# A change to a kernel

A Trainium2 kernel in raw Bass. Each change is traced through the code before it is run; then its result is given, and at the end why.

## The inputs

From the reference program:

~~~python
D_MODEL = 1024
BATCH = 1
SEQ = 512
DEPTH = 1
DEC_BATCH = 1
DEC_SEQ = 32
PAST_LEN = 256
CHUNK = 64
D_HGRN = D_MODEL
HGRN_EXPAND = 128
HGRN_HEADS = D_HGRN // HGRN_EXPAND
HGRN_DK = HGRN_EXPAND
HGRN_DV = D_HGRN // HGRN_HEADS
HGRN_BLOCK = CHUNK // 4
D_RWKV = D_MODEL
RWKV_HEAD = 64
RWKV_HEADS = D_RWKV // RWKV_HEAD
DECAY_LORA = max(32, int(round(1.8 * D_RWKV ** 0.5 / 32)) * 32)
ICL_LORA = max(32, int(round(1.8 * D_RWKV ** 0.5 / 32)) * 32)
GATE_LORA = max(32, int(round(0.6 * D_RWKV ** 0.8 / 32)) * 32)
RWKV_GN_EPS = 64e-5
N_RWKV_IN = 3 * D_RWKV + DECAY_LORA + ICL_LORA + GATE_LORA
N_IN = 4 * D_HGRN + N_RWKV_IN + 2 * D_MODEL
N_MEM = 256
X_HEADS = 4
X_HEAD_DIM = D_MODEL // X_HEADS
N_GROUPS = 4
EXPERTS_PER_GROUP = 8
N_EXPERTS = N_GROUPS * EXPERTS_PER_GROUP
TOP_K = 2
D_EXPERT = D_MODEL // 4
NORM_EPS = 1e-6
kernel_name = 'hgrn2_rwkv7_memxattn_hmoe_stream_step'
~~~

The reference program's inputs, by name, type and shape:

~~~text
x_prompt: float32 [1, 512, 1024]
x_sample: float32 [1, 32, 1024]
mem_prompt: float32 [1, 256, 1024]
cache_mem_k: float32 [1, 1, 256, 4, 256]
cache_mem_v: float32 [1, 1, 256, 4, 256]
state_hgrn: float32 [1, 1, 8, 128, 128]
state_rwkv: float32 [1, 1, 16, 64, 64]
state_rwkv_shift: float32 [1, 1, 1, 3360]
norm_mix_g: float32 [1, 1024]
w_in: float32 [1, 1024, 9504]
hgrn_lower_bounds: float32 [2, 1024]
hgrn_norm_g: float32 [1, 128]
rwkv_mu: float32 [1, 3360]
rwkv_w0: float32 [1, 1024]
rwkv_w2: float32 [1, 64, 1024]
rwkv_a0: float32 [1, 1024]
rwkv_a2: float32 [1, 64, 1024]
rwkv_g2: float32 [1, 160, 1024]
rwkv_k_k: float32 [1, 1024]
rwkv_k_a: float32 [1, 1024]
rwkv_r_k: float32 [1, 16, 64]
rwkv_ln_g: float32 [1, 1024]
rwkv_ln_b: float32 [1, 1024]
w_out: float32 [1, 1024, 1024]
norm_x_g: float32 [1, 1024]
norm_mem_g: float32 [1, 1024]
wq_x: float32 [1, 1024, 1024]
wk_x: float32 [1, 1024, 1024]
wv_x: float32 [1, 1024, 1024]
wo_x: float32 [1, 1024, 1024]
norm_ffn_g: float32 [1, 1024]
router_group_w: float32 [1, 1024, 4]
router_group_b: float32 [1, 4]
router_expert_w: float32 [1, 1024, 32]
router_expert_b: float32 [1, 4, 8]
expert_w_gate: float32 [1, 32, 1024, 256]
expert_w_up: float32 [1, 32, 1024, 256]
expert_w_down: float32 [1, 32, 256, 1024]
norm_final_g: float32 [1024]
~~~

## The kernel

This version passes the check below. Parts that the changes do not touch are left out, as marked.

~~~python
from contextlib import ExitStack
# ... lines 2 to 7 stand in the diff
P = 128
D = 1024
FT = D // P
SEQ = 512
DEC = 32
N = SEQ + DEC
HALF = N // 2
CH = 64
NCH = SEQ // CH
BW = 1 + (NCH + 1) * CH + 1
HEADS = 8
DECAY_L, ICL_L, GATE_L = 64, 64, 160
LORA = DECAY_L + ICL_L + GATE_L
N_RWKV = 3 * D + LORA
COL_RWKV = 4 * D
COL_GATES = COL_RWKV + N_RWKV
MEM = 256
XH = 4
XSCALE = (D // XH) ** -0.5
# ... lines 27 to 31 left out
UNIT = 256
TT = 5
BLK = 96
TOP_K = 2
NBLK = -(-((TOP_K * N - EXPERTS) // BLK + EXPERTS) // 2) * 2
NSLOT = NBLK * BLK
MAXB = -(-N // BLK)
U32 = mybir.dt.uint32
I32 = mybir.dt.int32
DECAY = 0.6065306597126334
LN2 = 0.6931471805599453
# ... lines 43 to 58 stand in the diff
        n *= s
    v = flat[:, base:base + n]
    if len(shape) == 2:
        v = v.rearrange("p (a b) -> p a b", a=shape[0])
    if len(shape) == 3:
        v = v.rearrange("p (a b c) -> p a b c", a=shape[0], b=shape[1])
    return v
class Room:
    def __init__(self, flat, n):
        self.flat, self.n, self.at = flat, n, 0
    def take(self, *shape):
        v = shaped(self.flat, self.at, shape)
        n = 1
        for s in shape:
            n *= s
        self.at += n
        assert self.at <= self.n, (self.at, self.n)
        return v
SCR = 12800
def build(nc, I, O):
    with ExitStack() as ctx:
        def sb(name, shape):
            return ctx.enter_context(nc.sbuf_tensor(name, shape, F32))
        S = Sems(nc)
        x_slots = nc.dram_tensor("x_slots", (NSLOT, D), F32, kind="Internal").ap()
# ... lines 84 to 89 stand in the diff
        lora = sb("lora", [P, 3, BW])
        ident = sb("ident", [P, P])
        ones = sb("ones", [P, P])
# ... lines 93 to 95 left out
        ca = sb("ca", [P, P])
        cb = sb("cb", [P, P])
        lbs = sb("lbs", [P, 2, FT])
# ... lines 99 to 104 stand in the diff
        VEC = ["norm_mix_g", "rwkv_w0", "rwkv_a0", "rwkv_k_k", "rwkv_k_a", "rwkv_r_k", "rwkv_ln_g", "rwkv_ln_b",
               "norm_x_g", "norm_mem_g", "norm_ffn_g", "norm_final_g", "lb0", "lb1"]
        NV = len(VEC) * FT
        def col(name, f=None):
            k = VEC.index(name) * FT
            return ca[:, k:k + FT] if f is None else ca[:, k + f:k + f + 1]
        MU, HG, SHIFT, NSH = 0, 27, 28, 27
        def frames(base, a, n, f0=0, f1=FT):
            return arena[:, base + f0:base + f1, bass.ds(a + 1, n)]
        def whole(base):
            return arena[:, base:base + FT, 1:1 + N]
        def over(c, n):
            return c.unsqueeze(2).to_broadcast([P, c.shape[1], n])
        def split_heads(b):
            return b.rearrange("p (a n) -> p a n", a=8)
        def norm_stage(k, src, dst, gain, n, sq):
            parts = [(0, n)] if n <= 512 else [(0, n // 2), (n // 2, n)]
            rs = scale_row[:, 0:n]
            def on_act(act):
                act.activation(sq, src, ACT.Square).then_inc(S[k + "_squares"], 1)
                act.wait_ge(S[k + "_sums"], 1)
                for h, (a, b) in enumerate(parts):
                    act.activation(rs[:, a:b], ps[:, h, 0:b - a], ACT.Sqrt, bias=eps_c, scale=1.0 / D).then_inc(S[k + "_rms"], 1)
            def on_pe(pe):
                pe.wait_ge(S[k + "_squares"], 1)
                for h, (a, b) in enumerate(parts):
                    for f in range(FT):
                        mm = pe.matmul(ps[:, h, 0:b - a], ones[:, :], sq[:, f, a:b], start=(f == 0), stop=(f == FT - 1))
                mm.then_inc(S[k + "_sums"], 1)
            def on_dve(dve):
                dve.wait_ge(S[k + "_rms"], len(parts))
                dve.reciprocal(rs, rs).then_inc(S[k + "_rrms"], 1)
                dve.wait_ge(S[k + "_rrms"], 1)
                for f in range(FT):
                    dve.scalar_tensor_tensor(out=dst[:, f, :], in0=src[:, f, :], scalar=gain(f), in1=rs,
                                             op0=ALU.mult, op1=ALU.mult).then_inc(S[k + "_normed"], 1)
            return on_act, on_pe, on_dve
        used = [0]
        def linear(jobs):
            spans = []
# ... lines 145 to 147 left out
            def on_sp(sp):
                for b0, (kind, w, c0, units, x, dst) in spans:
                    wv = w.rearrange("(k p) n -> p k n", p=P)
                    with sp.Fori(0, units // 2) as i:
                        n = sp.snap(i + (b0 + 1))
                        for s in range(2):
                            sp.wait_ge(S[f"slot{s}_free"], n)
                            sp.dma_start(ring[:, s], wv[:, :, bass.ds(i * (2 * UNIT) + (c0 + s * UNIT), UNIT)]).then_inc(S[f"slot{s}_loaded"], 16)
            def on_pe(pe):
                for b0, (kind, w, c0, units, x, dst) in spans:
                    with pe.Fori(0, units // 2) as i:
                        n = pe.snap(i + (b0 + 1))
                        n16 = pe.snap(i * 16 + (b0 + 1) * 16)
                        for s in range(2):
                            pe.wait_ge(S[f"banks{s}_free"], n)
                            pe.wait_ge(S[f"slot{s}_loaded"], n16)
# ... lines 164 to 168 left out
                            else:
                                for o in range(UNIT // P):
                                    for h in range(2):
                                        for k in range(FT):
                                            mm = pe.matmul(ps[:, 4 * s + 2 * o + h, 0:HALF], ring[:, s, k, o * P:(o + 1) * P],
                                                           arena[:, x + k, 1 + h * HALF:1 + (h + 1) * HALF],
                                                           start=(k == 0), stop=(k == FT - 1))
                            mm.then_inc(S[f"slot{s}_free"], 1)
            def leave(eng, on_dve):
                for b0, (kind, w, c0, units, x, dst) in spans:
                    if (kind == "add") != on_dve:
                        continue
                    with eng.Fori(0, units // 2) as i:
                        n = eng.snap(i + (b0 + 2))
                        for s in range(2):
                            eng.wait_ge(S[f"slot{s}_free"], n)
                            if kind == "rows":
                                last = eng.copy(dst[:, :, bass.ds(i * (2 * UNIT) + s * UNIT, UNIT)], ps[:, 4 * s:4 * s + 2, 0:UNIT])
                            else:
                                for o in range(UNIT // P):
                                    src = ps[:, 4 * s + 2 * o:4 * s + 2 * o + 2, 0:HALF]
                                    to = arena[:, bass.ds(i * 4 + (dst + 2 * s + o), 1), 1:1 + N].rearrange("p o (h n) -> p (o h) n", h=2)
                                    if kind == "keep":
                                        last = eng.copy(to, src)
                                    else:
# ... lines 194 to 199 stand in the diff
            n = P if t < TT - 1 else DEC
            for f0 in (0, 4):
                x_groups.append((x_tok[0:n, t, :], n, f0, arena[:, H + f0:H + f0 + 4, 1 + t * P:1 + t * P + n]))
        with nc.Block() as block:
            @block.sync
            def _(sp):
                sp.dma_start(x_tok[:, 0:4, :], I["x_prompt"][0].rearrange("(t p) d -> p t d", p=P)).then_inc(S["x_in"], 16)
                sp.dma_start(x_tok[0:DEC, 4, :], I["x_sample"][0]).then_inc(S["x_in"], 16)
            @block.scalar
            def _(act):
                for s in range(2):
                    act.sem_inc(S[f"banks{s}_free"], 1)
                for v, name in enumerate(VEC):
                    if name == "rwkv_r_k":
                        src = I[name][0].rearrange("(f a) b -> f (a b)", f=FT)
                    elif name == "norm_final_g":
                        src = I[name].rearrange("(f p) -> f p", f=FT)
                    elif name in ("lb0", "lb1"):
                        src = I["hgrn_lower_bounds"][int(name[2])].rearrange("(f p) -> f p", f=FT)
                    else:
                        src = I[name][0].rearrange("(f p) -> f p", f=FT)
                    act.dma_start(rows_a[v * FT:(v + 1) * FT, :], src).then_inc(S["rows_a_in"], 16)
# ... lines 222 to 224 left out
                for base, src in ((MU, I["rwkv_mu"][0]), (SHIFT, I["state_rwkv_shift"][0, 0, 0])):
                    act.dma_start(rows_b[base:base + full, :], src[0:full * P].rearrange("(f p) -> f p", p=P)).then_inc(S["rows_b_in"], 16)
                    act.dma_start(rows_b[base + full:base + full + 1, 0:rest], src[full * P:N_RWKV].unsqueeze(0)).then_inc(S["rows_b_in"], 16)
                act.dma_start(rows_b[HG:HG + 1, :], I["hgrn_norm_g"]).then_inc(S["rows_b_in"], 16)
                for i, (src, n, f0, dst) in enumerate(x_groups):
                    if i % 2:
                        act.wait_ge(S["x_turned"], i + 1)
                        act.copy(dst, ps[:, i % 8, :].rearrange("p (f n) -> p f n", f=4)[:, :, 0:n]).then_inc(S["x_kept_odd"], 1)
            @block.gpsimd
            def _(pool):
                pool.memset(rows_b[:, :], 0.0).then_inc(S["rows_b_cleared"], 1)
                pool.memset(ident[:, :], 0.0).then_inc(S["ident_zero"], 1)
                pool.memset(ones[:, :], 1.0).then_inc(S["consts"], 1)
                pool.memset(eps_c, EPS).then_inc(S["consts"], 1)
                pool.memset(gn_eps_c, GN_EPS).then_inc(S["consts"], 1)
                pool.memset(kk_c, 15.0 * LN2).then_inc(S["consts"], 1)
                pool.wait_ge(S["ident_zero"], 1)
                pool.affine_select(out=ident[:, :], in_=ident[:, :], compare_op=ALU.not_equal, fill=1.0, base=0,
                                   pattern=[[-1, P]], channel_multiplier=1).then_inc(S["ident_ready"], 1)
            @block.tensor
            def _(pe):
                for s in range(2):
                    pe.sem_inc(S[f"slot{s}_free"], 1)
# ... lines 248 to 257 left out
                pe.transpose(ps[:, 3, 0:NV], rows_a[0:NV, :], ident[0:NV, 0:NV]).then_inc(S["vectors_turned"], 1)
                pe.wait_ge(S["rows_b_in"], 80)
                pe.wait_ge(S["x_kept_even"], 3)
                pe.transpose(ps[:, 4, 0:P], rows_b[:, :], ident[:, :]).then_inc(S["vectors_turned"], 1)
            @block.vector
            def _(dve):
                dve.memset(arena[:, 0:B2, 1 + N:BW], 0.0).then_inc(S["pads"], 1)
                dve.memset(arena[:, 0:B2, 0:1], 0.0).then_inc(S["pads"], 1)
# ... lines 266 to 270 left out
                for i, (src, n, f0, dst) in enumerate(x_groups):
                    if i % 2 == 0:
                        dve.wait_ge(S["x_turned"], i + 1)
                        dve.tensor_copy(dst, ps[:, i % 8, :].rearrange("p (f n) -> p f n", f=4)[:, :, 0:n]).then_inc(S["x_kept_even"], 1)
                dve.wait_ge(S["vectors_turned"], 1)
                dve.tensor_copy(ca[:, 0:NV], ps[:, 3, 0:NV]).then_inc(S["vectors"], 1)
                dve.wait_ge(S["vectors_turned"], 2)
                dve.tensor_copy(cb[:, :], ps[:, 4, 0:P]).then_inc(S["vectors"], 1)
        S.end_stage()
# ... lines 280 to 306 stand in the diff
                act.wait_ge(S["q_silu"], 1)
# ... lines 308 to 320 stand in the diff
                dve.wait_ge(S["lb_ready"], 1)
                dve.tensor_scalar(one_m_lb, lb, -1.0, 1.0, ALU.mult, ALU.add).then_inc(S["lb_ready"], 1)
                dve.wait_ge(S["lb_ready"], 2)
                dve.wait_ge(S["pads2"], 2)
                dve.wait_ge(S["f_sig"], 1)
                for f in range(FT):
                    t = arena[:, B3 + f, 1:1 + N]
                    dve.tensor_scalar(t, t, one_m_lb[:, f:f + 1], lb[:, f:f + 1], ALU.mult, ALU.add).then_inc(S["f_ready"], 1)
                dve.memset(arena[:, B3:B3 + FT, 1 + N:BW], 1.0).then_inc(S["f_ready"], 1)
                dve.wait_ge(S["q_sig"], 1)
                dve.tensor_tensor(whole(B2), whole(B2), sq_all, ALU.mult).then_inc(S["q_silu"], 1)
                dve.wait_ge(S["ga_sig"], 1)
                dve.tensor_tensor(whole(B6), whole(B6), whole(B5), ALU.mult).then_inc(S["gates"], 1)
                dve.wait_ge(S["g_sig"], 1)
                dve.wait_ge(S["gates"], 1)
                dve.scalar_tensor_tensor(out=whole(B5), in0=whole(B6), scalar=cb[:, HG:HG + 1], in1=sq_all, op0=ALU.mult, op1=ALU.mult).then_inc(S["gates"], 1)
        S.end_stage()
        room = Room(scr[:, :], SCR)
# ... lines 339 to 355 left out
        def hgrn_act(act, c, n):
            act.wait_ge(S["h_chunk_done"], n)
            act.activation(g_s, frames(B3, c * CH, CH), ACT.Ln).then_inc(S["h_g"], 1)
            act.copy(v_s, frames(B4, c * CH, CH)).then_inc(S["h_v"], 1)
            act.wait_ge(S["h_b"], n)
            act.activation(eb, b_s, ACT.Exp).then_inc(S["h_eb"], 1)
            act.activation(enb, b_s, ACT.Exp, scale=-1.0).then_inc(S["h_enb"], 1)
            act.wait_ge(S["h_v_turned"], n)
            act.copy(v_tok, bank[2].rearrange("p (a b) -> p a b", a=4)).then_inc(S["h_v_tok"], 1)
            act.wait_ge(S["h_k_turned"], n)
            act.copy(k_tok, bank[1].rearrange("p (a b) -> p a b", a=4)).then_inc(S["h_k_tok"], 1)
# ... lines 367 to 369 left out
            act.activation(o_rs, bank[3].rearrange("p (q a t) -> p q a t", q=2, a=4), ACT.Ln, bias=eps_c, scale=1.0 / P).then_inc(S["h_ln_ms"], 1)
            act.wait_ge(S["h_ln_ms"], n)
            act.activation(o_rs, o_rs, ACT.Exp, scale=-0.5).then_inc(S["h_rs"], 1)
        def hgrn_dve(dve, c, n):
# ... lines 374 to 378 left out
            dve.tensor_tensor(q16, frames(B2, c * CH, CH), eb, ALU.mult).then_inc(S["h_q16"], 1)
# ... lines 380 to 406 left out
        def hgrn_pe(pe, c, n):
# ... lines 408 to 433 left out
            for m in range(2):
# ... lines 435 to 438 left out
                for h in range(HEADS):
                    at = (h // 2) * CH + 32 * m
# ... lines 441 to 444 left out
                for h in range(HEADS):
                    part = slice(64 * (h % 2) + 32 * m, 64 * (h % 2) + 32 * m + 32)
# ... lines 447 to 451 left out
        with nc.Block() as block:
            @block.gpsimd
            def _(pool):
# ... lines 455 to 480 left out
                pool.sem_inc(S["h_chunk_done"], 1)
            @block.sync
            def _(sp):
                heads = "h k v -> k h v"
                sp.wait_ge(S["h_chunk_done"], NCH + 1)
                sp.dma_start(O["hgrn_prompt"][0, 0].rearrange(heads, h=HEADS), state[:, :, :]).then_inc(S["h_state_out"], 16)
                sp.wait_ge(S["h_state_out"], 16)
                sp.dma_start(state[:, :, :], I["state_hgrn"][0, 0].rearrange(heads, h=HEADS)).then_inc(S["h_state_in"], 16)
# ... lines 489 to 495 stand in the diff
                    hgrn_act(act, c, act.snap(c + 1))
                hgrn_act(act, NCH, NCH + 1)
            @block.vector
            def _(dve):
                with dve.Fori(0, NCH) as c:
                    hgrn_dve(dve, c, dve.snap(c + 1))
                dve.wait_ge(S["h_state_in"], 16)
                hgrn_dve(dve, NCH, NCH + 1)
            @block.tensor
            def _(pe):
                with pe.Fori(0, NCH) as c:
                    hgrn_pe(pe, c, pe.snap(c + 1))
# ... lines 508 to 540 stand in the diff
        rroom = Room(ring_flat, 2 * FT * UNIT)
        room = Room(scr[:, :], SCR)
        wa2, g2a, g2b = room.take(D), room.take(D), room.take(D)
        d16low, d16up, offup, strictup, inclup, eye = (room.take(CH) for _ in range(6))
        r_scan = room.take(FT * CH)
        v_d, l_d, l_s, l_a = room.take(FT, CH), room.take(3, CH), room.take(3, CH), room.take(3, CH)
        sa = room.take(2, FT, CH)
        sg_s, a_s = sa[:, 0], sa[:, 1]
# ... lines 549 to 556 left out
        g_raw = hroom.take(FT, CH)
# ... lines 558 to 563 left out
        z_s, u_s = rroom.take(FT, CH), rroom.take(FT, CH)
        a2t2 = hroom.take(2, FT, CH)
        a4, t4, t8, qt, q_inv = (hroom.take(FT, CH) for _ in range(5))
# ... lines 567 to 598 left out
        def rwkv_pool(pool, c, cur, nxt):
# ... lines 600 to 602 left out
            if nxt:
# ... lines 604 to 607 left out
                pool.tensor_tensor(l_d, prev, now, ALU.subtract).then_inc(S["r_ld"], 1)
# ... lines 609 to 612 left out
                pool.tensor_tensor(l_s, l_d, now, ALU.add).then_inc(S["r_l"], 1)
            if cur:
# ... lines 615 to 619 left out
                pool.wait_ge(S["r_g"], n)
                pool.tensor_tensor(gg, g_raw, frames(B6, c * CH, CH), ALU.mult).then_inc(S["r_gg"], 1)
            if nxt:
# ... lines 623 to 627 left out
                pool.tensor_tensor(v_d, prev, now, ALU.subtract).then_inc(S["r_vd"], 1)
# ... lines 629 to 638 left out
        def rwkv_act(act, c, cur, nxt):
            n, m = counts(act, c)
            def keep_bank(cond, done, k, b, to, sem):
                if cond:
                    act.wait_ge(S[done], k)
                    act.copy(to, split_heads(bank[b])).then_inc(S[sem], 1)
            if cur:
                act.wait_ge(S["r_sq2"], n)
# ... lines 647 to 674 stand in the diff
            keep_bank(cur, "r_f2_done", n, 5, f2, "r_f2")
            if nxt:
                act.wait_ge(S["r_b"], m)
                act.activation(iw, rb_s, ACT.Exp, scale=DECAY).then_inc(S["r_iw"], 1)
                if cur:
                    act.wait_ge(S["r_wend"], n)
                act.activation(w_cur, rb_s, ACT.Exp, scale=-DECAY).then_inc(S["r_w"], 1)
            keep_bank(cur, "r_mt_done", n, 7, mt, "r_mt")
            keep_bank(cur, "r_u_done", n, 1, u_s, "r_u")
            keep_bank(cur, "r_o_done", n, 2, o_c, "r_o")
            keep_bank(nxt, "r_rk_ss", m, 7, rk_s, "r_rks")
# ... lines 686 to 688 left out
            keep_bank(nxt, "r_b_turned", m, 6, b_tok, "r_b_tok")
            if cur:
                act.wait_ge(S["r_var"], n)
                act.activation(o_r, split_heads(bank[5]), ACT.Ln, scale=1.0 / 64, bias=gn_eps_c).then_inc(S["r_ln_var"], 1)
                act.wait_ge(S["r_ln_var"], n)
                act.activation(o_r, o_r, ACT.Exp, scale=-0.5).then_inc(S["r_rstd"], 1)
            keep_bank(nxt, "r_k_turned", m, 7, k_tok2, "r_k_tok")
            keep_bank(nxt, "r_v_turned", m, 5, v_tok2, "r_v_tok")
        def rwkv_dve(dve, c, cur, nxt, last):
            n, m = counts(dve, c)
            pad = slice(DEC, CH)
            two = lambda b: ps[:, b:b + 2, :].rearrange("p b (a e t) -> p (b a) e t", a=4, e=2)
            def add_power(k, b):
                dve.wait_ge(S[f"r_q{k}_done"], n)
                dve.wait_ge(S[f"r_qt{k - 1}"], n)
                dve.tensor_tensor(qt, qt, split_heads(bank[b]), ALU.add).then_inc(S[f"r_qt{k}"], 1)
            if nxt:
                r_cur, k_cur = frames_of_next(B2, c), frames_of_next(B3, c)
                dve.tensor_tensor(d_k, frames_of_next(B3, c, 1), k_cur, ALU.subtract).then_inc(S["r_kd"], 1)
                dve.tensor_tensor(d_r, frames_of_next(B2, c, 1), r_cur, ALU.subtract).then_inc(S["r_rd"], 1)
# ... lines 709 to 715 left out
                dve.tensor_tensor(r_s, d_r, r_cur, ALU.add).then_inc(S["r_r"], 1)
                dve.wait_ge(S["r_k"], m)
                dve.tensor_tensor(kk, k_s2, over(col("rwkv_k_k"), CH), ALU.mult).then_inc(S["r_kk0"], 1)
# ... lines 719 to 731 stand in the diff
                dve.tensor_scalar(rn, split_heads(bank[3]), 1e-24, None, ALU.max).then_inc(S["r_ssm"], 1)
            if cur:
                add_power(3, 6)
            if nxt:
                dve.wait_ge(S["r_wlora"], m)
                dve.tensor_tensor(sg_s, split_heads(bank[1]), over(col("rwkv_w0"), CH), ALU.add)
                dve.tensor_tensor(a_s, split_heads(bank[4]), over(col("rwkv_a0"), CH), ALU.add).then_inc(S["r_pre"], 1)
# ... lines 739 to 748 stand in the diff
                    dve.wait_ge(S["r_pad"], 1)
                dve.tensor_tensor_scan(flat2(rb_s), r_scan, flat2(sg_s), 0.0, ALU.mult, ALU.add).then_inc(S["r_b"], 1)
            if cur:
                dve.wait_ge(S["r_f"], n)
                dve.tensor_tensor(y_s, ff[:, 0], pairs(eye), ALU.add).then_inc(S["r_y1"], 1)
            if nxt:
# ... lines 755 to 761 left out
            if nxt:
# ... lines 763 to 766 left out
            if cur:
                dve.wait_ge(S["r_y2"], n)
                dve.wait_ge(S["r_f3_done"], n)
                dve.tensor_tensor(y_s, y_s, split_heads(bank[6]), ALU.add).then_inc(S["r_y"], 1)
            if nxt:
# ... lines 772 to 777 left out
                dve.sem_inc(S["r_kmod"], 1)
# ... lines 779 to 781 left out
            if cur:
                dve.wait_ge(S["r_o_done"], n)
                dve.tensor_tensor(st, st, split_heads(bank[3]), ALU.add).then_inc(S["r_st0"], 1)
# ... lines 785 to 790 left out
            if cur:
                dve.wait_ge(S["r_mean"], n)
                dve.wait_ge(S["r_o"], n)
                dve.scalar_tensor_tensor(out=o_c, in0=split_heads(bank[4]), scalar=-1.0 / 64, in1=o_c, op0=ALU.mult, op1=ALU.add).then_inc(S["r_oc"], 1)
            if nxt:
                dve.wait_ge(S["r_t_done"], m)
                dve.tensor_tensor(t1, split_heads(bank[0]), pairs(d16low), ALU.mult).then_inc(S["r_t1"], 1)
# ... lines 798 to 813 left out
            if cur:
# ... lines 815 to 822 left out
                dve.wait_ge(S["r_gg"], n)
# ... lines 824 to 826 left out
        def rwkv_pe(pe, c, cur, nxt):
# ... lines 828 to 836 left out
            if cur:
                pe.wait_ge(S["r_v_tok"], n)
                pe.sem_inc(S["r_core_begun"], 1)
# ... lines 840 to 874 left out
            if cur:
# ... lines 876 to 882 left out
                mm.then_inc(S["r_z_done"], 1)
# ... lines 884 to 887 left out
            if nxt:
                pe.wait_ge(S["r_la_sg"], m)
# ... lines 890 to 892 left out
                mm.then_inc(S["r_glora"], 1)
            if cur:
                const()
                pe.wait_ge(S["r_qt4"], n)
                turn_heads(pe, 5, qt).then_inc(S["r_q_turned"], 1)
                const()
                pe.wait_ge(S["r_nt"], n)
                pe.wait_ge(S["r_q"], n)
                per_head(pe, 6, nt, q_inv)
                per_head(pe, 7, q_inv, nt).then_inc(S["r_f_done"], 1)
# ... lines 903 to 912 left out
                pe.wait_ge(S["r_z"], n)
                if nxt:
                    pe.wait_ge(S["r_pre"], m)
                pe.wait_ge(S["r_mt"], n)
                per_head(pe, 1, mt, z_s).then_inc(S["r_u_done"], 1)
# ... lines 918 to 925 left out
                if nxt:
                    const()
                    pe.wait_ge(S["r_g"], m)
# ... lines 929 to 976 left out
        with nc.Block() as block:
            @block.gpsimd
            def _(pool):
# ... lines 980 to 1009 left out
                pool.sem_inc(S["r_masks"], 1)
                pool.sem_inc(S["r_chunk_done"], 1)
# ... lines 1012 to 1018 left out
            def _(sp):
# ... lines 1020 to 1024 left out
                for (r0, _), name in zip(ends, ("shift_prompt", "shift_sample")):
                    out = O[name][0, 0, 0]
                    sp.dma_start(out[0:full * P].rearrange("(f p) -> f p", p=P), shift_rows[r0:r0 + full, :]).then_inc(S["r_shift_out"], 16)
                    sp.dma_start(out[full * P:N_RWKV].unsqueeze(0), shift_rows[r0 + full:r0 + full + 1, 0:rest]).then_inc(S["r_shift_out"], 16)
# ... lines 1029 to 1037 left out
            def _(act):
                rwkv_act(act, -1, False, True)
                with act.Fori(0, NCH - 1) as c:
                    rwkv_act(act, c, True, True)
                rwkv_act(act, NCH - 1, True, True)
                act.wait_ge(S["r_end_turned"], 1)
                act.copy(st_vk, split_heads(bank[6])).then_inc(S["r_state_turned"], 1)
                act.wait_ge(S["r_state_out"], 16)
                rwkv_act(act, NCH, True, False)
                act.wait_ge(S["r_end_turned"], 2)
                act.copy(st_vk, split_heads(bank[6])).then_inc(S["r_state_turned"], 1)
            @block.vector
            def _(dve):
# ... lines 1051 to 1065 left out
                for g, base in enumerate((B2, B3, B4)):
                    dve.tensor_copy(arena[:, base:base + FT, SEQ:SEQ + 1], cb[:, SHIFT + 8 * g:SHIFT + 8 * g + 8].unsqueeze(2)).then_inc(S["r_shift_swapped"], 1)
# ... lines 1068 to 1071 left out
                dve.tensor_copy(st, split_heads(bank[7])).then_inc(S["r_swapped"], 1)
# ... lines 1073 to 1102 left out
        l_sp, l_pe, l_leave = linear([("add", I["w_out"][0], 0, 4, B5, H),
# ... lines 1104 to 1113 left out
        with nc.Block() as block:
            @block.sync
            def _(sp):
                sp.dma_start(flat[:, H * BW:(H + FT) * BW], h_kept).then_inc(S["h_back"], 16)
                sp.dma_start(mem_tok, I["mem_prompt"][0].rearrange("(t p) d -> p t d", p=P)).then_inc(S["mem_in"], 16)
                sp.dma_start(k_mem[1], I["cache_mem_k"][0, 0].rearrange("(t p) h d -> p t (h d)", p=P)).then_inc(S["cache_in"], 16)
                sp.dma_start(v_mem[1], I["cache_mem_v"][0, 0].rearrange("(t p) h d -> p t (h d)", p=P)).then_inc(S["cache_in"], 16)
                l_sp(sp)
                rows = "(t p) h d -> p t (h d)"
                sp.wait_ge(S["banks0_free"], used[0] + 1)
                sp.wait_ge(S["banks1_free"], used[0] + 1)
                sp.dma_start(O["mem_k"][0, 0].rearrange(rows, p=P), k_mem[0]).then_inc(S["mem_out"], 16)
                sp.dma_start(O["mem_v"][0, 0].rearrange(rows, p=P), v_mem[0]).then_inc(S["mem_out"], 16)
                sp.wait_ge(S["mem_out"], 32)
            @block.scalar
            def _(act):
                act.wait_ge(S["memT"], 4)
                m_act(act)
                l_leave(act, False)
            @block.tensor
            def _(pe):
# ... lines 1135 to 1147 left out
                pe.wait_ge(S["banks0_free"], used[0] + 1)
                pe.wait_ge(S["banks1_free"], used[0] + 1)
# ... lines 1150 to 1169 left out
        l_sp, l_pe, l_leave = linear([("keep", I["wq_x"][0], 0, 4, XN, B2)])
        with nc.Block() as block:
            @block.sync
            def _(sp):
                l_sp(sp)
            @block.scalar
            def _(act):
                n_act(act)
                l_leave(act, False)
            @block.tensor
            def _(pe):
                n_pe(pe)
                pe.wait_ge(S["x_normed"], FT)
                pe.wait_ge(S["x_rms"], 2)
                l_pe(pe)
            @block.vector
            def _(dve):
                n_dve(dve)
# ... lines 1188 to 1190 left out
        def attention_act(act, t, n, m):
            act.wait_ge(S["a_tile_done"], n)
            act.copy(q_s[:, :, 0:m], frames(B2, t * P, m)).then_inc(S["a_q"], 1)
            act.wait_ge(S["a_shifted"], n)
            act.activation(p_s[0:m], p_s[0:m], ACT.Exp, scale=XSCALE).then_inc(S["a_exp"], 1)
# ... lines 1196 to 1233 left out
            def _(pool):
                pool.sem_inc(S["a_tile_done"], 1)
            @block.scalar
            def _(act):
                with act.Fori(0, tiles) as t:
                    attention_act(act, t, act.snap(t + 1), P)
                attention_act(act, tiles, tiles + 1, DEC)
            @block.vector
            def _(dve):
                with dve.Fori(0, tiles) as t:
                    attention_dve(dve, t, dve.snap(t + 1), P)
                attention_dve(dve, tiles, tiles + 1, DEC)
            @block.tensor
            def _(pe):
                with pe.Fori(0, tiles) as t:
                    attention_pe(pe, t, pe.snap(t + 1), P, 0)
                attention_pe(pe, tiles, tiles + 1, DEC, 1)
        S.end_stage()
        l_sp, l_pe, l_leave = linear([("add", I["wo_x"][0], 0, 4, B3, H)])
# ... lines 1253 to 1268 left out
        before = eroom.take(P)
# ... lines 1270 to 1303 left out
            def _(sp):
                sp.dma_start(w_route[:, :, 0:GROUPS], I["router_group_w"][0].rearrange("(k p) n -> p k n", p=P)).then_inc(S["route_in"], 16)
                sp.dma_start(w_route[:, :, GROUPS:NR], I["router_expert_w"][0].rearrange("(k p) n -> p k n", p=P)).then_inc(S["route_in"], 16)
                sp.dma_start(b_route[0:1, 0:GROUPS], I["router_group_b"]).then_inc(S["route_in"], 16)
                sp.dma_start(b_route[0:1, GROUPS:NR], I["router_expert_b"].rearrange("a g e -> a (g e)")).then_inc(S["route_in"], 16)
                l_sp(sp)
# ... lines 1310 to 1522 left out
            def _(pool):
                pool.dma_start(gain_rows, I["norm_final_g"].partition_broadcast(P)).then_inc(S["slot_gain_in"], 16)
                with pool.Fori(0, ITER) as i:
                    for s in range(2):
                        pool.wait_ge(S["m_y"], i * 2 + (s + 3))
                        pool.dma_start(y_slots[bass.ds(i * (2 * BLK) + s * BLK, BLK), :], y_b[s][0:BLK]).then_inc(S[f"m_y{s}_out"], 16)
                        pool.wait_ge(S[f"m_y{s}_out"], i * 16 + 16)
                        pool.sem_inc(S[f"m_y{s}_free"], 1)
            @block.scalar
            def _(act):
                keep_x(act, 0, 0)
                keep_x(act, 0, 1)
                silu(act, 0, 0)
                with act.Fori(0, ITER - 1) as i:
                    for s in range(2):
                        keep_x(act, i + 1, s)
                        silu(act, i + s, 1 - s)
                silu(act, ITER - 1, 1)
# ... lines 1541 to 1557 left out
            def _(dve):
                hidden(dve, 0, 0)
                with dve.Fori(0, ITER - 1) as i:
                    for s in range(2):
                        hidden(dve, i + s, 1 - s)
                        keep_y(dve, i, s)
                hidden(dve, ITER - 1, 1)
                keep_y(dve, ITER - 1, 0)
                keep_y(dve, ITER - 1, 1)
# ... lines 1567 to 1570 left out
        with nc.Block() as block:
            @block.gpsimd
            def _(pool):
                for t in range(TT):
                    for k in range(TOP_K):
                        m = tokens(t)
                        pool.indirect_dma_start(res[t][k][0:m], None, y_slots, bass.IndirectOffsetOnAxis(slot_i[k][0:m, t:t + 1], 0)).then_inc(S[f"y_in{t}"], 16)
# ... lines 1578 to 1598 left out
            def _(act):
                for t in range(TT):
                    m = tokens(t)
                    act.wait_ge(S["y_sum"], 2 * t + 2)
                    act.activation(y_sq[0:m], h_tok[0:m, t, :], ACT.Square, accum_out=ss[0:m, t:t + 1]).then_inc(S["y_ss"], 1)
                    act.wait_ge(S["y_ss"], t + 1)
                    act.activation(rstd[0:m, t:t + 1], ss[0:m, t:t + 1], ACT.Sqrt, bias=eps_c[0:m], scale=1.0 / D).then_inc(S["y_rms"], 1)
            @block.sync
            def _(sp):
                for t in range(TT):
                    sp.wait_ge(S["y_done"], t + 1)
                    dst = O["y_prompt"][0, t * P:(t + 1) * P, :] if t < TT - 1 else O["y_sample"][0]
                    sp.dma_start(dst, h_tok[0:tokens(t), t, :]).then_inc(S["y_out"], 16)
                sp.wait_ge(S["y_out"], 16 * TT)
# ... lines 1613 to 1632 left out
    for name, shape in _OUTS:
# ... lines 1634 to 1637 left out
~~~

## The check

Each version is built for the chip and then run in the instruction-level simulator with its race detector on. The run must end, and the outputs must be finite and agree with the reference within bounds. A version can fail by a data race, a semaphore race, a deadlock, NaN or inf, wrong values, a read of memory that it has not written, or a refusal by the build. The simulator fills memory that was never written with NaN and refuses most reads of bytes that still belong to an earlier tile. The race detector takes semaphore waits and drains, with what follows from them, as order. Queue order serves between TensorE's matmuls and transposes, except in the row-tile case below; on another engine it does not order a compute instruction's write after an earlier compute instruction's read, whatever the distance. It also counts as data races, when nothing orders them, two engines on one PSUM bank and 32-partition quadrant, reads included; two matmuls from different row tiles of one tiling mode into one bank and quadrant; and two Pool instructions in which different Q7 cores both read or both write the same 16 partitions, the cores being counted from each operand's start partition. A wait on an engine's compute instruction covers its earlier compute instructions. Most reads of SBUF or PSUM bytes last written under another tensor's name are refused, padding included.

## Change 1, to the kernel above

~~~diff
--- before.py
+++ after.py
@@ -2,6 +2,7 @@
 import concourse.bass as bass
 from concourse import mybir
 F32 = mybir.dt.float32
+F32R = mybir.dt.float32r
 ALU = mybir.AluOpType
 ACT = mybir.ActivationFunctionType
 AX_X = mybir.AxisListType.X
@@ -43,16 +44,17 @@
 H, XN, B2, B3, B4, B5, B6 = (FT * i for i in range(7))
 class Sems:
     def __init__(self, nc):
-        self.nc, self.by_name, self.kept = nc, {}, {}
+        self.nc, self.by_name, self.kept, self.stage = nc, {}, {}, 1
     def __getitem__(self, name):
         where = self.kept if name.startswith(("slot", "banks")) else self.by_name
         if name not in where:
-            where[name] = self.nc.alloc_semaphore(name)
+            where[name] = self.nc.alloc_semaphore(name if where is self.kept else f"{name}_{self.stage}")
         return where[name]
     def end_stage(self):
         self.nc.clear_and_free_semaphores(list(self.by_name.values()))
         self.nc.all_engine_barrier()
         self.by_name = {}
+        self.stage += 1
 def shaped(flat, base, shape):
     n = 1
     for s in shape:
@@ -84,6 +86,9 @@
         y_slots = nc.dram_tensor("y_slots", (NSLOT, D), F32, kind="Internal").ap()
         h_kept = nc.dram_tensor("h_kept", (P, FT * BW), F32, kind="Internal").ap()
         arena = sb("arena", [P, 7 * FT, BW])
+        arena_at = nc.sbuf_base - 7 * FT * BW * 4
+        def rounded(name, at, *shape):
+            return nc.alloc_sbuf_tensor_at(name, [P, *shape], F32R, offset=at)
         flat = arena[:, :, :].rearrange("p f n -> p (f n)")
         ring = sb("ring", [P, 2, FT, UNIT])
         ring_flat = ring[:, :, :, :].rearrange("p s k n -> p (s k n)")
@@ -99,6 +104,7 @@
         tiny = sb("tiny", [P, 4])
         scale_row = sb("scale_row", [P, BW])
         scr = sb("scr", [P, SCR])
+        scr_at = nc.sbuf_base - SCR * 4
         ps = ctx.enter_context(nc.psum_tensor("ps", [P, 8, 512], F32))
         bank = [ps[:, b, :] for b in range(8)]
         eps_c, gn_eps_c, kk_c = tiny[:, 0:1], tiny[:, 1:2], tiny[:, 2:3]
@@ -194,6 +200,94 @@
                                         last = eng.tensor_tensor(to, to, src, ALU.add)
                             last.then_inc(S[f"banks{s}_free"], 1)
             return on_sp, on_pe, leave
+        class Split:
+            def __init__(self, name, jobs, x_hi, x_lo, parts_at):
+                self.jobs, self.in_x, self.out_hi = jobs, x_lo, x_hi
+                self.x_hi = rounded(name + "_x_hi", arena_at + x_hi * BW * 4, FT, BW)
+                self.x_lo = rounded(name + "_x_lo", arena_at + x_lo * BW * 4, FT, BW)
+                self.hi, self.lo = ([rounded(f"{name}_{part}{j}", scr_at + 4 * (parts_at + (2 * k + j) * FT * UNIT), FT, UNIT)[:, :, :]
+                                     for j in range(2)] for k, part in enumerate(("hi", "lo")))
+                self.total = sum(job[3] for job in jobs) // 2
+            def spans(self):
+                b0 = 0
+                for job in self.jobs:
+                    yield b0, job
+                    b0 += job[3] // 2
+            def wait_all_kept(self, eng):
+                for j in range(2):
+                    eng.wait_ge(S[f"w{j}_kept"], self.total + 1)
+            def on_sp(self, sp):
+                for b0, (kind, w, c0, units, dst) in self.spans():
+                    wv = w.rearrange("(k p) n -> p k n", p=P)
+                    with sp.Fori(0, units // 2) as i:
+                        n = sp.snap(i + (b0 + 1))
+                        for j in range(2):
+                            sp.wait_ge(S[f"w{j}_lo"], n)
+                            sp.dma_start(ring[:, j], wv[:, :, bass.ds(i * (2 * UNIT) + (c0 + j * UNIT), UNIT)]).then_inc(S[f"w{j}_loaded"], 16)
+            def start_pe(self, pe):
+                for j in range(2):
+                    for name in ("lo", "used", "kept"):
+                        pe.sem_inc(S[f"w{j}_{name}"], 1)
+            def products(self, pe, out, hi, lo, h):
+                for k in range(FT):
+                    xh, xl = (x[:, k, 1 + h * HALF:1 + (h + 1) * HALF] for x in (self.x_hi, self.x_lo))
+                    pe.matmul(out, hi[:, k], xh, start=(k == 0), stop=False)
+                    pe.matmul(out, hi[:, k], xl, start=False, stop=False)
+                    mm = pe.matmul(out, lo[:, k], xh, start=False, stop=(k == FT - 1))
+                return mm
+            def on_pe(self, pe):
+                for b0, (kind, w, c0, units, dst) in self.spans():
+                    with pe.Fori(0, units // 2) as i:
+                        n, n2 = pe.snap(i + (b0 + 1)), pe.snap(i + (b0 + 2))
+                        for j in range(2):
+                            pe.wait_ge(S[f"w{j}_kept"], n)
+                            pe.wait_ge(S[f"w{j}_lo"], n2)
+                            for o in range(UNIT // P):
+                                for h in range(2):
+                                    mm = self.products(pe, ps[:, 4 * j + 2 * o + h, 0:HALF], self.hi[j][:, :, o * P:(o + 1) * P],
+                                                       self.lo[j][:, :, o * P:(o + 1) * P], h)
+                            mm.then_inc(S[f"w{j}_used"], 1)
+            def make_hi(self, act, j, n):
+                act.wait_ge(S[f"w{j}_used"], n)
+                act.wait_ge(S[f"w{j}_loaded"], n * 16)
+                act.copy(self.hi[j], ring[:, j]).then_inc(S[f"w{j}_hi"], 1)
+            def make_lo(self, dve, j, n):
+                dve.wait_ge(S[f"w{j}_hi"], n)
+                dve.tensor_tensor(self.lo[j], ring[:, j], self.hi[j].bitcast(F32), ALU.subtract).then_inc(S[f"w{j}_lo"], 1)
+            def leave(self, eng, kind, dst, i, j, n):
+                eng.wait_ge(S[f"w{j}_used"], n)
+                for o in range(UNIT // P):
+                    src = ps[:, 4 * j + 2 * o:4 * j + 2 * o + 2, 0:HALF]
+                    to = arena[:, bass.ds(i * 4 + (dst + 2 * j + o), 1), 1:1 + N].rearrange("p o (h n) -> p (o h) n", h=2)
+                    last = eng.copy(to, src) if kind == "keep" else eng.tensor_tensor(to, to, src, ALU.add)
+                last.then_inc(S[f"w{j}_kept"], 1)
+            def on_parts(self, eng, make, leaves):
+                make(eng, 0, 1)
+                for b0, (kind, w, c0, units, dst) in self.spans():
+                    def step(i, n, n2, more):
+                        for j in range(2):
+                            if j == 0 or more:
+                                make(eng, 1 - j, n if j == 0 else n2)
+                            if kind == leaves:
+                                self.leave(eng, kind, dst, i, j, n2)
+                    final = b0 + units // 2 == self.total
+                    with eng.Fori(0, units // 2 - final) as i:
+                        step(i, eng.snap(i + (b0 + 1)), eng.snap(i + (b0 + 2)), True)
+                    if final:
+                        step(units // 2 - 1, self.total, self.total + 1, False)
+            def on_act(self, act):
+                self.on_parts(act, self.make_hi, "keep")
+            def on_dve(self, dve):
+                self.on_parts(dve, self.make_lo, "add")
+            def split_x_act(self, act, ready):
+                for f in range(FT):
+                    act.wait_ge(S[ready], f + 1)
+                    act.copy(self.x_hi[:, f, 1:1 + N], arena[:, self.in_x + f, 1:1 + N]).then_inc(S["x_hi"], 1)
+            def split_x_dve(self, dve):
+                for f in range(FT):
+                    dve.wait_ge(S["x_hi"], f + 1)
+                    hi, x = arena[:, self.out_hi + f, 1:1 + N], arena[:, self.in_x + f, 1:1 + N]
+                    dve.tensor_tensor(self.x_lo[:, f, 1:1 + N], x, hi, ALU.subtract).then_inc(S["x_lo"], 1)
         x_tok = shaped(flat, B2 * BW, (TT, D))
         x_groups = []
         for t in range(TT):
@@ -280,27 +374,28 @@
         w_in = I["w_in"][0]
         sq_all = shaped(scr[:, :], 0, (FT, N))
         n_act, n_pe, n_dve = norm_stage("mix", whole(H), whole(XN), lambda f: col("norm_mix_g", f), N, sq_all)
-        l_sp, l_pe, l_leave = linear([("keep", w_in, 0, 16, XN, B2), ("keep", w_in, COL_GATES, 4, XN, B6)])
+        lin = Split("mix", [("keep", w_in, 0, 16, B2), ("keep", w_in, COL_GATES, 4, B6)], H, XN, FT * N)
         lb, one_m_lb = lbs[:, 0, :], lbs[:, 1, :]
         zeros = lora[:, :, :].rearrange("p t n -> p (t n)")[:, 0:1536]
         with nc.Block() as block:
             @block.gpsimd
             def _(pool):
-                pool.dma_start(h_kept, flat[:, H * BW:(H + FT) * BW]).then_inc(S["slots_zeroed"], 16)
+                pool.dma_start(h_kept, flat[:, H * BW:(H + FT) * BW]).then_inc(S["h_spilled"], 16)
                 rows = NSLOT * D // P // 1536
                 pool.dma_start(x_slots.rearrange("(p a) d -> p (a d)", p=P).rearrange("p (r c) -> p r c", r=rows),
                                zeros.unsqueeze(1).to_broadcast([P, rows, 1536])).then_inc(S["slots_zeroed"], 16)
             @block.sync
             def _(sp):
-                l_sp(sp)
+                lin.on_sp(sp)
             @block.scalar
             def _(act):
                 n_act(act)
-                l_leave(act, False)
+                act.wait_ge(S["h_spilled"], 16)
+                lin.split_x_act(act, "mix_normed")
+                lin.on_act(act)
                 act.wait_ge(S["lb_diff"], 1)
                 act.activation(lb, lb, ACT.Sigmoid).then_inc(S["lb_ready"], 1)
-                act.wait_ge(S["banks0_free"], used[0] + 1)
-                act.wait_ge(S["banks1_free"], used[0] + 1)
+                lin.wait_all_kept(act)
                 act.activation(whole(B3), whole(B3), ACT.Sigmoid).then_inc(S["f_sig"], 1)
                 act.activation(whole(B6), whole(B6), ACT.Sigmoid).then_inc(S["ga_sig"], 1)
                 act.activation(sq_all, whole(B2), ACT.Sigmoid).then_inc(S["q_sig"], 1)
@@ -308,13 +403,16 @@
                 act.activation(sq_all, whole(B5), ACT.Sigmoid).then_inc(S["g_sig"], 1)
             @block.tensor
             def _(pe):
+                lin.start_pe(pe)
                 n_pe(pe)
-                pe.wait_ge(S["mix_normed"], FT)
+                pe.wait_ge(S["x_lo"], FT)
                 pe.wait_ge(S["mix_rms"], 2)
-                l_pe(pe)
+                lin.on_pe(pe)
             @block.vector
             def _(dve):
                 n_dve(dve)
+                lin.split_x_dve(dve)
+                lin.on_dve(dve)
                 dve.memset(arena[:, B2:B6 + FT, 1 + N:BW], 0.0).then_inc(S["pads2"], 1)
                 dve.memset(arena[:, B2:B6 + FT, 0:1], 0.0).then_inc(S["pads2"], 1)
                 dve.tensor_tensor(lb, col("lb0"), col("lb1"), ALU.subtract).then_inc(S["lb_diff"], 1)
@@ -489,7 +587,7 @@
                 sp.wait_ge(S["h_chunk_done"], NCH + 2)
                 sp.dma_start(O["hgrn_sample"][0, 0].rearrange(heads, h=HEADS), state[:, :, :]).then_inc(S["h_state_out"], 16)
                 sp.wait_ge(S["h_state_out"], 32)
-                sp.wait_ge(S["slots_zeroed"], 32)
+                sp.wait_ge(S["slots_zeroed"], 16)
             @block.scalar
             def _(act):
                 with act.Fori(0, NCH) as c:
@@ -508,33 +606,42 @@
                 pe.wait_ge(S["h_state_in"], 16)
                 hgrn_pe(pe, NCH, NCH + 1)
         S.end_stage()
-        l_sp, l_pe, l_leave = linear([("keep", w_in, COL_RWKV, 12, XN, B2), ("keep", w_in, COL_GATES + D, 4, XN, B6)])
-        w_lora = shaped(scr[:, :], 0, (FT, LORA))
-        lora_tiles = [(0, P), (P, P), (2 * P, LORA - 2 * P)]
+        lin = Split("rwkv", [("keep", w_in, COL_RWKV, 12, B2), ("keep", w_in, COL_GATES + D, 4, B6)], H, XN, 0)
+        lora_tiles = -(-LORA // P)
+        w_lora = shaped(scr[:, :], 4 * FT * UNIT, (FT, lora_tiles * P))
+        lora_hi, lora_lo = (rounded(f"lora_{part}", scr_at + 4 * k * FT * lora_tiles * P, FT, lora_tiles * P)[:, :, :] for k, part in enumerate(("hi", "lo")))
         with nc.Block() as block:
             @block.sync
             def _(sp):
-                sp.dma_start(w_lora, w_in.rearrange("(k p) n -> p k n", p=P)[:, :, COL_RWKV + 3 * D:COL_RWKV + N_RWKV]).then_inc(S["w_lora_in"], 16)
-                l_sp(sp)
+                sp.dma_start(w_lora[:, :, 0:LORA], w_in.rearrange("(k p) n -> p k n", p=P)[:, :, COL_RWKV + 3 * D:COL_RWKV + N_RWKV]).then_inc(S["w_lora_in"], 16)
+                lin.on_sp(sp)
             @block.scalar
             def _(act):
-                l_leave(act, False)
+                lin.on_act(act)
+                act.wait_ge(S["w_lora_in"], 16)
+                act.wait_ge(S["w_lora_pad"], 1)
+                act.copy(lora_hi, w_lora).then_inc(S["lora_hi"], 1)
                 act.wait_ge(S["lora_done"], 1)
-                for t, (c0, m) in enumerate(lora_tiles):
+                for t in range(lora_tiles):
+                    m = min(P, LORA - t * P)
                     act.copy(lora[0:m, t, 1:1 + N].rearrange("p (h n) -> p h n", h=2), ps[0:m, 2 * t:2 * t + 2, 0:HALF]).then_inc(S["lora_kept"], 1)
                 act.activation(whole(B6), whole(B6), ACT.Sigmoid).then_inc(S["gb_sig"], 1)
             @block.tensor
             def _(pe):
-                l_pe(pe)
-                pe.wait_ge(S["w_lora_in"], 16)
-                pe.wait_ge(S["banks0_free"], used[0] + 1)
-                pe.wait_ge(S["banks1_free"], used[0] + 1)
-                for t, (c0, m) in enumerate(lora_tiles):
+                lin.start_pe(pe)
+                lin.on_pe(pe)
+                pe.wait_ge(S["lora_lo"], 1)
+                lin.wait_all_kept(pe)
+                for t in range(lora_tiles):
                     for h in range(2):
-                        for k in range(FT):
-                            mm = pe.matmul(ps[0:m, 2 * t + h, 0:HALF], w_lora[:, k, c0:c0 + m],
-                                           arena[:, XN + k, 1 + h * HALF:1 + (h + 1) * HALF], start=(k == 0), stop=(k == FT - 1))
+                        mm = lin.products(pe, ps[:, 2 * t + h, 0:HALF], lora_hi[:, :, t * P:(t + 1) * P], lora_lo[:, :, t * P:(t + 1) * P], h)
                 mm.then_inc(S["lora_done"], 1)
+            @block.vector
+            def _(dve):
+                dve.memset(w_lora[:, :, LORA:lora_tiles * P], 0.0).then_inc(S["w_lora_pad"], 1)
+                lin.on_dve(dve)
+                dve.wait_ge(S["lora_hi"], 1)
+                dve.tensor_tensor(lora_lo, w_lora, lora_hi.bitcast(F32), ALU.subtract).then_inc(S["lora_lo"], 1)
         S.end_stage()
         hroom = Room(flat[:, H * BW:(H + FT) * BW], FT * BW)
         xroom = Room(flat[:, XN * BW:(XN + FT) * BW], FT * BW)
@@ -647,28 +754,27 @@
                 act.copy(a2t2, ps[:, 5:7, :].rearrange("p e (a b) -> p e a b", a=8)).then_inc(S["r_a2t2"], 1)
             if nxt:
                 act.wait_ge(S["r_l"], m)
-                act.activation(l_a[0:64, 0, :], l_s[0:64, 0, :], ACT.Exp, scale=-2.0)
-                act.activation(l_a[:, 1:3, :], l_s[:, 1:3, :], ACT.Exp, scale=-1.0).then_inc(S["r_la_exp"], 1)
+                act.activation(l_a[0:64, 0, :], l_s[0:64, 0, :], ACT.Sigmoid, scale=2.0)
+                act.activation(l_a[:, 1:3, :], l_s[:, 1:3, :], ACT.Sigmoid).then_inc(S["r_la_sg"], 1)
                 act.wait_ge(S["r_kk0"], m)
                 act.activation(rn, kk, ACT.Square).then_inc(S["r_kk_sq"], 1)
             keep_bank(cur, "r_sq4", n, 6, t4, "r_t4")
             keep_bank(cur, "r_sq4", n, 5, a4, "r_a4")
             keep_bank(cur, "r_sq8", n, 5, t8, "r_t8")
-            if nxt:
+            keep_bank(cur, "r_z_done", n, 0, z_s, "r_z")
+            if nxt:
+                act.wait_ge(S["r_pre"], m)
+                act.activation(sa, sa, ACT.Sigmoid).then_inc(S["r_sa"], 1)
+            keep_bank(cur, "r_q_turned", n, 5, q_inv, "r_q")
+            if nxt:
+                if cur:
+                    act.wait_ge(S["r_gg"], n)
+                act.wait_ge(S["r_glora"], m)
+                act.copy(g_raw, split_heads(bank[2])).then_inc(S["r_g"], 1)
                 act.wait_ge(S["r_ssm"], m)
                 act.activation(rn, rn, ACT.Ln, scale=2.0 ** 30).then_inc(S["r_ln_ss"], 1)
                 act.wait_ge(S["r_ln_ss"], m)
                 act.activation(rn, rn, ACT.Exp, scale=-0.5, bias=kk_c).then_inc(S["r_rn"], 1)
-            keep_bank(cur, "r_z_done", n, 0, z_s, "r_z")
-            if nxt:
-                act.wait_ge(S["r_pre"], m)
-                act.activation(sa, sa, ACT.Exp, scale=-1.0).then_inc(S["r_sa_exp"], 1)
-            keep_bank(cur, "r_q_turned", n, 5, q_inv, "r_q")
-            if nxt:
-                if cur:
-                    act.wait_ge(S["r_gg"], n)
-                act.wait_ge(S["r_glora"], m)
-                act.copy(g_raw, split_heads(bank[2])).then_inc(S["r_g"], 1)
             if cur:
                 act.wait_ge(S["r_f_done"], n)
                 act.copy(ff, ps[:, 6:8, :].rearrange("p e (a b) -> p e a b", a=8)).then_inc(S["r_f"], 1)
@@ -719,13 +825,7 @@
             if cur:
                 add_power(2, 7)
             if nxt:
-                dve.wait_ge(S["r_la_exp"], m)
-                dve.tensor_scalar(l_a[0:64, 0, :], l_a[0:64, 0, :], 1.0, None, ALU.add)
-                dve.tensor_scalar(l_a[:, 1:3, :], l_a[:, 1:3, :], 1.0, None, ALU.add).then_inc(S["r_la_1"], 1)
-                dve.wait_ge(S["r_la_1"], m)
-                dve.reciprocal(l_a[0:64, 0, :], l_a[0:64, 0, :]).then_inc(S["r_la_tr"], 1)
-                dve.reciprocal(l_a[:, 1:3, :], l_a[:, 1:3, :]).then_inc(S["r_la_sg"], 1)
-                dve.wait_ge(S["r_la_tr"], m)
+                dve.wait_ge(S["r_la_sg"], m)
                 dve.tensor_scalar(l_a[0:64, 0, :], l_a[0:64, 0, :], 2.0, -1.0, ALU.mult, ALU.add).then_inc(S["r_la_th"], 1)
                 dve.wait_ge(S["r_kk_ss"], m)
                 dve.wait_ge(S["r_kk_sq"], m)
@@ -739,10 +839,6 @@
             if cur:
                 add_power(4, 7)
             if nxt:
-                dve.wait_ge(S["r_sa_exp"], m)
-                dve.tensor_scalar(sa, sa, 1.0, None, ALU.add).then_inc(S["r_sa_1"], 1)
-                dve.wait_ge(S["r_sa_1"], m)
-                dve.reciprocal(sa, sa).then_inc(S["r_sa"], 1)
                 dve.wait_ge(S["r_sa"], m)
                 if last:
                     dve.memset(sg_s[:, :, pad], 0.0).then_inc(S["r_pad"], 1)
~~~

### Trace

1. Hunks in order.
- `F32R` is defined.
- `Sems` adds a stage suffix to the names of semaphores that are not kept.
- `arena_at`, `rounded` and `scr_at` let new tensors be placed over the bytes of `arena` and `scr`.
- `Split` adds weight parts `hi`/`lo`, activation parts `x_hi` (over H) and `x_lo` (over XN), semaphores `w{j}_loaded/hi/lo/used/kept`, and all eight banks.
- The mix stage replaces `linear` with `Split`, and gives the H spill its own semaphore `h_spilled`.
- The HGRN stage's wait on `slots_zeroed` goes from 32 to 16.
- The RWKV projection uses `Split` and a padded lora weight.
- The RWKV chunk code uses Sigmoid on ScalarE in place of Exp, add and reciprocal, and moves the Ln/Exp pair for `rn` later.

2. Semaphore names. `slots_zeroed` starts with "slot", so `where` is `self.kept`; it survives `end_stage`. One DMA now increments it, so 16 is the full count. `h_spilled` is not kept; `act.wait_ge(S["h_spilled"], 16)` uses it in the same stage. The counts agree.

3. Addresses. BW = 1 + 9·64 + 1 = 578. `arena` takes 56·578·4 = 129472 bytes per partition, and `arena_at` is taken right after its allocation. `mix_x_hi` is at `arena_at` + 0, eight rows; `mix_x_lo` is at row 8. The parts in `scr` start at FT·N = 4352 floats and take 4·2048, ending at 12544 of 12800. `sq_all` ends at 4352. In the RWKV stage the parts end at 8192 and `w_lora` takes 8·384 = 3072, to 11264. No overrun.

4. Weight loop, is it live? PE's `start_pe` puts 1 on lo, used and kept. SP waits `w0_lo` ≥ 1 and loads. ACT `make_hi(0,1)` waits used 1 and loaded 16, then hi becomes 1. DVE waits hi 1, and lo becomes 2. PE at i=0 waits kept 1 and lo 2, then used becomes 2. Inside the loop, `make(1, n)` with n=1 precedes `leave(0, n2)` with n2=2, then `make(0, 2)`, then `leave(1, 2)`. Middle trip i=4: make slot 1 with 5, leave slot 0 at 6, make slot 0 with 6. The total is 8+2 = 10. The second job runs one Fori trip (n=9, n2=10), then `step(1, 10, 11, False)`: make slot 1 with 10, leave both at 11. PE's last wait is lo 11, which is 1 + 10 parts. `wait_all_kept` asks 11 and gets 1 + 10. It closes with no cycle.

5. Races on those buffers. SP's reload of `ring[:, j]` waits for lo, which follows DVE's read and, through hi, ACT's read. ACT rewrites `hi` after used, which PE raises after waiting for lo, so DVE's read of `hi` is covered too. DVE rewrites `lo` after hi, which followed used. The banks are written after kept and read after used. All are ordered.

6. The H overwrite. ACT writes `self.x_hi[:, f, ...]` over H row f. The spill is finished (`h_spilled` 16). The Square read of H is behind `mix_sums`, which ACT waited for. DVE's norm read of row f raises `mix_normed`, and ACT waits f+1. For f=0 that is 1 and for f=7 it is 8. No race there. DVE's write of `x_lo` over XN row f follows `x_hi` f+1, so it follows ACT's read of the row. Ordered as well.

7. Which name does each read of split data use? For the weights, `make_lo` reads `self.hi[j].bitcast(F32)`, so the bytes ACT wrote as `mix_hi0` are read as `mix_hi0`. For the activations, ACT writes `act.copy(self.x_hi[:, f, 1:1 + N], ...)`, where `x_hi` is the tensor `mix_x_hi`. DVE then builds `hi, x = arena[:, self.out_hi + f, 1:1 + N], arena[:, self.in_x + f, 1:1 + N]`. With `out_hi` = H = 0, that is `arena` rows 0 to 7, exactly the bytes last written under `mix_x_hi`. The check refuses most reads of bytes last written under another tensor's name. `x` itself was written by the norm under `arena`, so only `hi` offends. Trip f=0 of `split_x_dve` already meets it, right after `x_hi` reaches 1; nothing rewrites H under `arena` in between. The values would have been right and the order is right, but the name is not.

8. Does the second stage repeat it? `lin = Split("rwkv", ..., H, XN, 0)` makes fresh tensors `rwkv_x_hi` and `rwkv_x_lo` over the same bytes, and no split_x call runs there. `products` reads `self.x_hi` under `rwkv_x_hi`, though the last printed writer was `mix_x_hi`. That is the same fault again, later, on TensorE. HGRN lines are partly left out, but no rewriting under the new name can happen there, since `rwkv_x_hi` is created only afterwards.

9. Operand legality. PE reads `hi`, `lo`, `x_hi` and `x_lo`, all F32R and each written by ACT or DVE as F32R output. Slices start at 4-byte multiples, 272 columns fit a bank, and each output uses all 128 partitions. The PSUM page of the Trainium skill puts one matmul output within one bank of 512 fp32 columns; 272 fits. The Trainium skill does not say more about float32r producers, and nothing printed shows a refusal by the build.

10. Lora part. `lora_hi` and `lora_lo` cover floats 0 to 6144, over `hi` and `lo0`. ACT has waited used 11 for both slots before the copy, and DVE waits `lora_hi`. `w_lora` columns 352 to 383 are zeroed by the memset, and ACT waits `w_lora_pad`. PE waits `lora_lo` and all kept. Banks 0 to 5 are then free, and ACT's reads wait `lora_done`. Clean.

11. RWKV chunk. The removed `r_la_exp`, `r_la_1`, `r_la_tr`, `r_sa_exp` and `r_sa_1` have no printed waiters left; `r_la_sg` and `r_sa` now come from ACT, once per chunk each. ACT's wait for `r_ssm` moves behind `r_glora`; DVE raises `r_ssm` before `r_pre`, so the printed lines show no cycle. DVE's wait for `r_rn` stands in omitted lines and is not judged.

12. Weighing. The certain fault met first is the DVE read of `arena` at H for f=0, whose bytes belong to `mix_x_hi`. The `rwkv_x_hi` read would come after it. Neither depends on the schedule. The loops, semaphores and space hold. Forecast: the run is expected to stop in the mix stage with a refused read of another tensor's bytes.

Verdict before the run: it reads memory that it has not written, or goes out of bounds (chance of passing: 10 in 100).

### Result

The version read memory that it had not written, or went out of bounds.

~~~text
RuntimeError: Attempt to read data for sbuf tensor arena (id: 6) accessed memory that's potentially conflicting with
  - mix_x_hi_210 (line 91, 
~~~

## Trying a fix

Step 7 found it: the tensor `arena` of the message is the operand `hi` in `split_x_dve`, and `mix_x_hi_210` is its writer's name; the message is cut after "line 91". Step 8's `rwkv_x_hi` and `rwkv_x_lo` are the same slip, so both are mended.

~~~diff
--- before.py
+++ after.py
@@ -201,9 +201,9 @@
                             last.then_inc(S[f"banks{s}_free"], 1)
             return on_sp, on_pe, leave
+        x_parts = [rounded(f"x_{part}", arena_at + row * BW * 4, FT, BW) for part, row in (("hi", H), ("lo", XN))]
         class Split:
             def __init__(self, name, jobs, x_hi, x_lo, parts_at):
                 self.jobs, self.in_x, self.out_hi = jobs, x_lo, x_hi
-                self.x_hi = rounded(name + "_x_hi", arena_at + x_hi * BW * 4, FT, BW)
-                self.x_lo = rounded(name + "_x_lo", arena_at + x_lo * BW * 4, FT, BW)
+                self.x_hi, self.x_lo = x_parts
                 self.hi, self.lo = ([rounded(f"{name}_{part}{j}", scr_at + 4 * (parts_at + (2 * k + j) * FT * UNIT), FT, UNIT)[:, :, :]
                                      for j in range(2)] for k, part in enumerate(("hi", "lo")))
@@ -287,5 +287,5 @@
                 for f in range(FT):
                     dve.wait_ge(S["x_hi"], f + 1)
-                    hi, x = arena[:, self.out_hi + f, 1:1 + N], arena[:, self.in_x + f, 1:1 + N]
+                    hi, x = self.x_hi[:, f, 1:1 + N].bitcast(F32), arena[:, self.in_x + f, 1:1 + N]
                     dve.tensor_tensor(self.x_lo[:, f, 1:1 + N], x, hi, ALU.subtract).then_inc(S["x_lo"], 1)
         x_tok = shaped(flat, B2 * BW, (TT, D))
~~~

Each half of the activations now has one tensor, written once in the mix stage and read under that name by DVE and by both stages' matmuls. Addresses, counts and space stay the same. What remains open is whether left-out HGRN lines touch H or XN, and whether the reordered RWKV chunk hides a race or a cycle. The printed order suggests neither, so a pass is likely. Chance of passing: 77 in 100.

The patched version passed the check.

The run confirms that reading `hi` through `self.x_hi` removes the refusal and that no other fault stops the version; it was not run on a chip. Of the two halves, DVE reads only `hi`; it writes `x_lo`, which the matmuls alone read. The patch changes only the names under which the bytes are reached, adds no wait and gives up no overlap or part of the change. The sharing through `x_parts` was not tested alone. `self.out_hi` and the argument `x_hi` are left without a use in `Split` and could go.

## Why change 1 failed

The case turns on the check's own rule that most reads of bytes last written under another tensor's name are refused. Before the change, `norm_stage` and `linear` reached the rows of H and XN through `arena` alone, so the rule had nothing to refuse there.

The repair only satisfies the name rule; the bits and the waits are as before. By the code, a chip would subtract the same fp32 words, so only the checker objects.

The trace in hindsight. Step 7 decided it. Step 8's fault in the second stage was not run; the patched version removes it by sharing `x_parts`. Step 10 is false in two numbers. `DECAY_L, ICL_L, GATE_L = 64, 64, 160` makes LORA 288, so the memset zeroes columns 288 to 383 of `w_lora`, not 352 to 383. The "rwkv" stage's total is 6 + 2 = 8, so ACT has waited `used` at 9 there, not 11. The order that step 10 claims holds, so its conclusion stands. Step 9's remark on float32r producers is false too: the DMA page of the Trainium skill states that a float32r destination of a DMA always casts. No printed DMA writes such a tensor, so nothing here turns on it. Recounted: 129472 bytes, 4352 + 8192 = 12544, 8192 + 3072 = 11264, and `kept` reaching 11 in the "mix" stage. Step 11 left the `r_rn` wait open on omitted lines; the patched version keeps those hunks and passes, which settles that and the doubt in step 9 about float32r operands, as far as this check goes.

To carry over. When a second tensor is placed over an existing buffer, check every later read of those bytes, in the same stage and in later ones, for the name under which they were last written.
